# Two-layer hybrid trunk: SSD with attention, gated delta rule, FFN

A Trainium2 kernel in Tile, and a series of changes to it. Each change is traced through the code, then its result is given.

`run` norms the input `x`, then runs `even` (state-space heads plus attention), `ffn(0)`, `odd` (gated delta rule over eight key heads) and `ffn(1)`. Weights arrive through `piece` in 1024-column blocks, are split into high and low fp32r parts, and `mm3` adds three matmuls per k-tile into PSUM. PSUM is one `nrm` bank plus up to seven banks that each phase divides among named chains; `sm` takes a bank of the current chain, or `nrm` where the chain has none. In `prep`, six levels of a block inversion use the fp16 tiles `zb`, whose one half is rewritten per level while the other half holds the identity. The scheduler derives all semaphores from the reads and writes of each tile, and a tile waits for its slot until the readers of the slot's earlier tile are done.

## The inputs

The reference program's inputs, by name, type and shape:

~~~text
x: float32 [1, 256, 1024]
p: float32 [2, 1, 256, 256]
norm_mix: float32 [2, 1024]
norm_ffn: float32 [2, 1024]
norm_ple: float32 [2, 1024]
w_in_even: float32 [1, 1024, 4112]
moba_q_norm: float32 [1, 64]
moba_k_norm: float32 [1, 64]
ssm_conv_w: float32 [1, 4, 1536]
ssm_conv_b: float32 [1, 1536]
ssm_dt_bias: float32 [1, 16]
ssm_a_log: float32 [1, 16]
ssm_d: float32 [1, 16]
ssm_norm: float32 [1, 1024]
w_out_even: float32 [1, 1536, 1024]
w_in_odd: float32 [1, 1024, 6176]
gdn_conv_w: float32 [1, 4, 4096]
gdn_dt_bias: float32 [1, 16]
gdn_a_log: float32 [1, 16]
gdn_norm: float32 [1, 128]
w_out_odd: float32 [1, 2048, 1024]
ffn_w_gate: float32 [2, 1024, 2816]
ffn_w_up: float32 [2, 1024, 2816]
ffn_conv_w: float32 [2, 3, 2816]
ffn_conv_b: float32 [2, 2816]
ffn_w_down: float32 [2, 2816, 1024]
ple_w_proj: float32 [2, 256, 1024]
ple_w_gate: float32 [2, 1024, 1024]
~~~

## The kernel

This version passes the check below. Parts that the changes do not touch are left out, as marked.

~~~python
from contextlib import ExitStack, contextmanager
import concourse.bass as bass
import concourse.tile as tile
from concourse import mybir
from concourse._compat import with_exitstack
F32 = mybir.dt.float32
F32R = mybir.dt.float32r
F16 = mybir.dt.float16
I32 = mybir.dt.int32
AF = mybir.ActivationFunctionType
ALU = mybir.AluOpType
AX = mybir.AxisListType
PSUM = bass.MemoryType.PSUM
P = 128
BLK = 1024
WARM = 30
WO = 7
AHEAD = 80
T = 256
D = 1024
KD = D // P
DFF = 2816
NF = DFF // P
EPS = 1e-6
EVEN_IN = 4112
ODD_IN = 6176
STREAM = (D * EVEN_IN + 1536 * D + D * ODD_IN + 2048 * D
          + 2 * (3 * D * DFF + 256 * D + D * D))
PV = {}
# ... lines 30 to 35 left out
NPV = _n
CC = {}
# ... lines 38 to 42 left out
NCC = _n
class Trunk:
    def __init__(self, ctx, tc, stream, xT, pT, pv, tok, cst, out):
# ... lines 46 to 53 left out
        self.cpool = ep(tc.tile_pool(name="cpool", bufs=1))
        self.rawp = ep(tc.tile_pool(name="rawp", bufs=4))
        self.splp = ep(tc.tile_pool(name="splp", bufs=4))
        self.smallp = ep(tc.tile_pool(name="smallp", bufs=3))
        self.chain = ""
        self.nrm = ep(tc.tile_pool(name="nrm", bufs=1, space=PSUM))
        warm = self.cpool.tile([P, 1], F32, tag="warm", name="warm")
        nc.vector.memset(warm, 0.0)
        nc.scalar.activation(warm, warm, AF.Exp)
        zt = self.cpool.tile([P, 256], F16, tag="zt", name="zt")
        nc.vector.memset(zt, 0.0)
        pz = self.nrm.tile([P, 512], F32, tag="nrm", name="pwarm")
        for _ in range(WARM):
            nc.tensor.matmul(pz[:, :T], zt[:, :P], zt, start=True, stop=True)
        self.pv = self.cpool.tile([P, NPV], F32, tag="pv", name="pv")
        nc.scalar.dma_start(self.pv, pv)
        xs = self.cpool.tile([P, KD, T], F32, tag="x", name="x")
# ... lines 71 to 73 left out
        self.tok = self.cpool.tile([P, 64], F32, tag="tok", name="tok")
        self.cst = self.cpool.tile([P, NCC], F32, tag="cst", name="cst")
        self.cst_src, self.tok_src = cst, tok
        self.pT = pT
        self.ones = self.cpool.tile([P, 1], F32, tag="ones", name="ones")
        nc.gpsimd.memset(self.ones, 1.0)
        self.ident = self.c("ident")
        self.id16 = self.cpool.tile([P, P], F16, tag="id16", name="id16")
        self.zb = [[self.cpool.tile([P, 4, P], F16, tag=f"zb{s}_{l}", name=f"zb{s}_{l}") for l in range(6)]
                   for s in range(1)]
    def c(self, name):
        o, w = CC[name]
        return self.cst[:, o:o + w]
    def v(self, name, i=0):
        o, _ = PV[name]
        return self.pv[:, o + i:o + i + 1]
    def uid(self, s):
        self.n += 1
        return f"{s}_{self.n}"
    @contextmanager
    def psum(self, **banks):
        assert sum(banks.values()) <= 7
        with self.tc.tile_pool(name=self.uid("psum"), bufs=1, space=PSUM) as pool:
            self.psp, self.banks = pool, banks
            yield
    def acc(self, s="acc"):
        return self.psp.tile([P, 512], F32, tag="acc", name=self.uid(s), bufs=self.banks["acc"])
    def sm(self, s="sm"):
        if self.chain in self.banks:
            return self.psp.tile([P, 512], F32, tag=self.chain, name=self.uid(s), bufs=self.banks[self.chain])
        return self.nrm.tile([P, 512], F32, tag="nrm", name=self.uid(s))
    def small(self, n, s="st", dt=F32):
        return self.smallp.tile([P, n], dt, tag=f"st{self.chain}{n}", name=self.uid(s), bufs=16 if n < 16 else 6)
    @contextmanager
    def on(self, chain):
        was, self.chain = self.chain, chain
        yield
        self.chain = was
    def piece(self, blocks, lo=None):
# ... lines 113 to 123 left out
        for g, cols in groups:
            raw = self.rawp.tile([P, BLK], F32, tag="raw", name=self.uid("raw"))
# ... lines 126 to 129 left out
            hi = self.splp.tile([P, BLK], F32R, tag="whi", name=self.uid("whi"))
            lo_ = self.splp.tile([P, BLK], F32R, tag="wlo", name=self.uid("wlo"))
# ... lines 132 to 142 left out
    def lo_engine(self, share):
        self.pshare += self.share if share is None else share
        if self.pshare >= 1.0:
            self.pshare -= 1.0
            return self.nc.gpsimd
        return self.nc.vector
    def mm3(self, out, w, a, start=True, stop=True):
        nc = self.nc
        n = len(a)
        for k in range(n):
            wh, wl = w[0][:, k], w[1][:, k]
            ah, al = a[k]
            nc.tensor.matmul(out, wh, ah, start=start and k == 0, stop=False)
            nc.tensor.matmul(out, wh, al, start=False, stop=False)
            nc.tensor.matmul(out, wl, ah, start=False, stop=stop and k == n - 1)
    def rsqrt(self, src, n, dst=None):
# ... lines 159 to 173 left out
        return y
    def split(self, src, hi, lo, scale=None):
        nc = self.nc
        if scale is None:
            nc.scalar.activation(hi, src, AF.Copy)
            nc.vector.tensor_tensor(lo, src, hi.bitcast(F32), op=ALU.subtract)
        else:
            nc.scalar.activation(hi, src, AF.Copy, scale=scale)
            nc.vector.scalar_tensor_tensor(out=lo, in0=src, scalar=scale, in1=hi.bitcast(F32),
                                           op0=ALU.mult, op1=ALU.subtract)
    def norm_begin(self, gain, pool=None):
        self.ngain, self.npool = gain, pool or self.cpool
        self.nss = None
        self.a = [None] * KD
    def norm_tile(self, m, late=False):
        nc = self.nc
        if m == KD - 1 and not late:
            self.norm_square(m)
        xh = self.npool.tile([P, T], F32R, tag=f"xh{m}", name=self.uid("xh"), bufs=1)
        xl = self.npool.tile([P, T], F32R, tag=f"xl{m}", name=self.uid("xl"), bufs=1)
        self.split(self.x[m], xh, xl, self.v(self.ngain, m))
        self.a[m] = (xh, xl)
        if m < KD - 1 and not late:
            self.norm_square(m)
    def norm_square(self, m, eng=None):
        nc = self.nc
        sq = self.smallp.tile([P, T], F32, tag="nsq", name=self.uid("nsq"), bufs=3)
        nc.scalar.activation(sq, self.x[m], AF.Square)
        if m == KD - 1:
            self.nlast = sq
        elif m == 0:
            self.nss = sq
        else:
            s = self.smallp.tile([P, T], F32, tag="nss", name=self.uid("nss"), bufs=2)
            (eng or nc.gpsimd).tensor_tensor(s, self.nss, sq, op=ALU.add)
            self.nss = s
    def norm_end(self):
        nc = self.nc
        ps = self.sm("nps")
        for c in range(2):
            nc.tensor.matmul(ps[:, c:c + 1], self.nss[:, c * P:(c + 1) * P], self.ones, start=True, stop=False)
            nc.tensor.matmul(ps[:, c:c + 1], self.nlast[:, c * P:(c + 1) * P], self.ones, start=False, stop=True)
        t = self.small(2)
        nc.vector.tensor_scalar(out=t, in0=ps[:, 0:2], scalar1=1.0 / D, scalar2=EPS, op0=ALU.mult, op1=ALU.add)
        r = self.cpool.tile([P, 2], F32, tag="rtok", name=self.uid("rtok"), bufs=2)
        self.rsqrt(t, 2, r)
        self.r = r
        self.R = self.cpool.tile([P, T], F32, tag="Rrep", name=self.uid("Rrep"), bufs=2)
        self.replicate(r, 2, self.R)
    def replicate(self, r, n, dst=None):
        nc = self.nc
        ps = self.sm("rep")
        for c in range(n):
            nc.tensor.transpose(ps[:, c * P:(c + 1) * P], r[:, c:c + 1].to_broadcast([P, P]), self.ident)
        if dst is None:
            return ps
        nc.scalar.activation(dst, ps[:, :n * P], AF.Copy)
        return dst
    def ffn(self, i, nxt):
        nc, tc = self.nc, self.tc
        with self.psum(acc=7), tc.tile_pool(name=f"ffn{i}", bufs=3) as fp:
            ys = []
            for f in range(NF):
                wg, wu = self.piece([("ffn_w_gate", i, 0, KD, f * P, P), ("ffn_w_up", i, 0, KD, f * P, P)])
                pg, pu = self.acc("pg"), self.acc("pu")
                self.mm3(pg[:, :T], wg, self.a)
                self.mm3(pu[:, :T], wu, self.a)
                g = fp.tile([P, T], F32, tag="g", name=self.uid("g"))
                nc.vector.tensor_tensor(g, pg[:, :T], self.R, op=ALU.mult)
                cw = lambda t: self.v(f"fcw{i}", f * 3 + t)
                h = fp.tile([P, T], F32, tag="h", name=self.uid("h"))
                nc.scalar.activation(h, g, AF.Identity, scale=cw(2), bias=self.v(f"fcb{i}", f))
                for s in (1, 2):
                    nc.vector.scalar_tensor_tensor(out=h[:, s:], in0=g[:, :T - s], scalar=cw(2 - s), in1=h[:, s:],
                                                   op0=ALU.mult, op1=ALU.add)
                sl = fp.tile([P, T], F32, tag="sl", name=self.uid("sl"))
                nc.scalar.activation(sl, h, AF.Silu)
                y = fp.tile([P, T], F32, tag="y", name=self.uid("y"))
                nc.vector.tensor_tensor(y, sl, pu[:, :T], op=ALU.mult)
                yh = fp.tile([P, T], F32R, tag=f"yh{f}", name=self.uid("yh"), bufs=1)
                yl = fp.tile([P, T], F32R, tag=f"yl{f}", name=self.uid("yl"), bufs=1)
                self.split(y, yh, yl)
                ys.append((yh, yl))
            self.norm_begin(f"ple{i}", fp)
            Rf = self.R
            for m in range(KD):
# ... lines 260 to 263 left out
                d = fp.tile([P, T], F32, tag="pleg", name=self.uid("d"), bufs=4)
# ... lines 265 to 270 left out
    def ple_proj(self, i, pool):
        nc = self.nc
        raw = self.rawp.tile([P, BLK], F32, tag="raw", name=self.uid("raw"))
        nc.sync.dma_start(raw[:, :2 * T], self.pT[:, i].rearrange("p k t -> p (k t)"))
        ph = self.splp.tile([P, BLK], F32R, tag="whi", name=self.uid("ph"))
        pl = self.splp.tile([P, BLK], F32R, tag="wlo", name=self.uid("pl"))
# ... lines 277 to 280 left out
        for m in range(KD):
            ps = self.acc("pp")
            self.mm3(ps[:, :T], ws[m], pa)
            t = pool.tile([P, T], F32, tag=f"pp{m}", name=self.uid("pp"), bufs=1)
            nc.scalar.activation(t, ps[:, :T], AF.Copy, scale=0.5)
            self.pp.append(t)
    def ple(self, i, nxt, pool):
# ... lines 288 to 291 left out
        for m0 in range(0, KD, 2):
            ws = self.piece([("ple_w_gate", i, 0, KD, (m0 + j) * P, P) for j in range(2)])
            for j in range(2):
# ... lines 295 to 297 left out
                g = pool.tile([P, T], F32, tag="pleg", name=self.uid("pleg"), bufs=4)
# ... lines 299 to 308 left out
    def conv4(self, pool, ps, w, b=None):
        nc = self.nc
        g = pool.tile([P, T], F32, tag="cg", name=self.uid("cg"), bufs=3)
        nc.vector.tensor_tensor(g, ps, self.R, op=ALU.mult)
        h = pool.tile([P, T], F32, tag="chh", name=self.uid("chh"), bufs=2)
        if b is None:
            nc.scalar.activation(h, g, AF.Copy, scale=w(3))
        else:
            nc.scalar.activation(h, g, AF.Identity, scale=w(3), bias=b)
        for s in (1, 2, 3):
            nc.vector.scalar_tensor_tensor(out=h[:, s:], in0=g[:, :T - s], scalar=w(3 - s), in1=h[:, s:],
                                           op0=ALU.mult, op1=ALU.add)
        return h
    def silu2(self, h, pool, dst):
        nc = self.nc
        t = pool.tile([P, T], F32, tag="cg", name=self.uid("cth"), bufs=3)
        nc.scalar.activation(t, h, AF.Tanh, scale=0.5)
        nc.vector.scalar_tensor_tensor(out=dst, in0=t, scalar=1.0, in1=h, op0=ALU.add, op1=ALU.mult)
        return dst
    def softplus(self, x, n, dst):
        nc = self.nc
        V = nc.vector
        ab, e, den, z, z2 = (self.small(n) for _ in range(5))
        V.scalar_tensor_tensor(out=ab, in0=x, scalar=-1.0, in1=x, op0=ALU.mult, op1=ALU.max)
        nc.scalar.activation(e, ab, AF.Exp, scale=-1.0)
        V.tensor_scalar(out=den, in0=e, scalar1=2.0, scalar2=None, op0=ALU.add)
        V.reciprocal(den, den)
# ... lines 336 to 340 left out
            q2 = self.small(n)
            V.scalar_tensor_tensor(out=q2, in0=q, scalar=1.0 / d, in1=z2, op0=ALU.add, op1=ALU.mult)
            q = q2
        l = self.small(n)
        V.scalar_tensor_tensor(out=l, in0=q, scalar=1.0, in1=z, op0=ALU.add, op1=ALU.mult)
        m = self.small(n)
        V.tensor_scalar(out=m, in0=x, scalar1=0.0, scalar2=None, op0=ALU.max)
        V.scalar_tensor_tensor(out=dst, in0=l, scalar=2.0, in1=m, op0=ALU.mult, op1=ALU.add)
        return dst
    def rowdram(self, col):
        nc = self.nc
        ps = self.sm("rowps")
        nc.tensor.transpose(ps[:32, :P], col, self.ident)
        rs = self.smallp.tile([32, P], F32, tag="rowsb", name=self.uid("rowsb"), bufs=1)
        nc.scalar.activation(rs, ps[:32, :P], AF.Copy)
        dr = self.dramp.tile([32, P], F32, tag=self.uid("rowdr"), name=self.uid("rowdr"))
        nc.scalar.dma_start(dr, rs)
        return dr
    def even(self):
        nc, tc = self.nc, self.tc
        with self.psum(acc=3, ssd=2, att=2), tc.tile_pool(name="even", bufs=2) as mp:
            self._even(mp)
    def _even(self, mp):
        nc = self.nc
        V, G, A, PE = nc.vector, nc.gpsimd, nc.scalar, nc.tensor
        W = "w_in_even"
        KEEP = lambda shape, tag, dt=F32: mp.tile(shape, dt, tag=tag, name=self.uid(tag), bufs=1)
        upper, upper8, ident = self.c("upper"), self.c("upper8"), self.ident
        wdt, = self.piece([(W, 0, 0, KD, 4096, 16)])
        pdt = self.acc("pdt")
# ... lines 371 to 382 left out
        dts = KEEP([16, T], "dts")
        A.activation(dts, pdt[:16, :T], AF.Copy)
        ps = self.sm("dtT")
        for c in range(2):
            PE.transpose(ps[:, c * 16:(c + 1) * 16], dts[:, c * P:(c + 1) * P], ident[:16, :16])
        dtr = KEEP([P, 32], "dtr")
        for c in range(2):
            V.scalar_tensor_tensor(out=dtr[:, c * 16:(c + 1) * 16], in0=ps[:, c * 16:(c + 1) * 16],
                                   scalar=self.r[:, c:c + 1], in1=self.tok[:, 0:16], op0=ALU.mult, op1=ALU.add)
        dt = KEEP([P, 32], "dt")
        self.softplus(dtr, 32, dt)
        ea = KEEP([P, 16], "ea")
        A.activation(ea, self.tok[:, 16:32], AF.Exp)
        dta = KEEP([P, 2, 16], "dta")
        V.scalar_tensor_tensor(out=dta, in0=dt.rearrange("p (c h) -> p c h", c=2), scalar=-1.0,
                               in1=ea.unsqueeze(1).to_broadcast([P, 2, 16]), op0=ALU.mult, op1=ALU.mult)
        pac = self.sm("pac")
        PE.matmul(pac[:, :32], upper, dta.rearrange("p c h -> p (c h)"), start=True, stop=True)
        ac = KEEP([P, 32], "ac")
        V.tensor_copy(ac, pac[:, :32])
        rdr = self.rowdram(ac)
        last = KEEP([P, 16], "last")
        nc.scalar.dma_start(last, rdr[0:16, P - 1:P].rearrange("h t -> (h t)").partition_broadcast(P))
        cross = KEEP([P, 16], "cross")
        V.tensor_tensor(cross, ac[:, 0:16], last, op=ALU.subtract)
        A.activation(self.id16, ident, AF.Copy)
        for t in self.zb[0]:
            G.tensor_copy(t, self.id16.unsqueeze(1).to_broadcast([P, 4, P]))
        sw = lambda t: (lambda j: self.v("scw", t * 4 + j))
        feat = {}
        def xbc(tiles):
            ws = [wbc[t] if t in wbc else self.piece([(W, 0, 0, KD, 2560 + t * P, P)])[0] for t in tiles]
            for w, t in zip(ws, tiles):
                ps = self.acc("pxbc")
                self.mm3(ps[:, :T], w, self.a)
                h = self.conv4(mp, ps[:, :T], sw(t), self.v("scb", t))
                feat[t] = self.silu2(h, mp, KEEP([P, T], f"xbc{t}"))
        zt = {}
        def zproj(m):
            w, = self.piece([(W, 0, 0, KD, 1536 + m * P, P)])
            ps = self.acc("pz")
            self.mm3(ps[:, :T], w, self.a)
            z = mp.tile([P, T], F32, tag="z", name=self.uid("z"), bufs=3)
            V.tensor_tensor(z, ps[:, :T], self.R, op=ALU.mult)
            self.silu2(z, mp, z)
            zt[m] = z
        xbc([8, 10])
# ... lines 430 to 433 left out
        for g in range(2):
            B, C = feat[8 + g], feat[10 + g]
            ps = self.sm("pG")
            PE.matmul(ps[:, 0:T], B[:, 0:P], C, start=True, stop=True)
            PE.matmul(ps[:, T:T + P], B[:, P:T], C[:, P:T], start=True, stop=True)
            t = KEEP([P, 3, P], f"gm{g}")
            V.tensor_tensor(t[:, 0], ps[:, 0:P], upper8, op=ALU.mult)
            A.activation(t[:, 1], ps[:, P:T], AF.Copy, scale=0.125)
            V.tensor_tensor(t[:, 2], ps[:, T:T + P], upper8, op=ALU.mult)
            gm.append(t)
        dhalf = KEEP([P, 8], "dhalf")
        o = PV["sd"][0]
        V.tensor_scalar(out=dhalf, in0=self.pv[:, o:o + 8], scalar1=0.5, scalar2=None, op0=ALU.mult)
        ytiles = []
        def ssd(t):
            xf = feat[t]
            AC = mp.tile([P, 2, 2, P], F32, tag="AC", name=self.uid("AC"), bufs=3)
            for c in range(2):
                nc.scalar.dma_start(AC[:, c], rdr[c * 16 + 2 * t:c * 16 + 2 * t + 2].rearrange("h t -> (h t)")
                                    .partition_broadcast(P))
            ps = self.sm("pxT")
            for c in range(2):
                PE.transpose(ps[:, c * P:(c + 1) * P], xf[:, c * P:(c + 1) * P], ident)
            xd = mp.tile([P, 2, 2, 64], F32, tag="xd", name=self.uid("xd"))
            dtb = dt.rearrange("p (c h) -> p c h", c=2)[:, :, 2 * t:2 * t + 2]
            V.tensor_tensor(xd, ps[:, :T].rearrange("p (c h d) -> p c h d", c=2, h=2),
                            dtb.unsqueeze(3).to_broadcast([P, 2, 2, 64]), op=ALU.mult)
            py = self.sm("pyT")
            for e in range(2):
                h = 2 * t + e
                E = mp.tile([P, 3, P], F32, tag="E", name=self.uid("E"), bufs=3)
                A.activation(E[:, 0], AC[:, 0, e], AF.Relu, scale=-1.0, bias=ac[:, h:h + 1])
                A.activation(E[:, 1], AC[:, 1, e], AF.Relu, scale=-1.0, bias=cross[:, h:h + 1])
                A.activation(E[:, 2], AC[:, 1, e], AF.Relu, scale=-1.0, bias=ac[:, 16 + h:17 + h])
                A.activation(E, E, AF.Exp, scale=-1.0)
                V.tensor_tensor(E, E, gm[t // 4], op=ALU.mult)
                rows = slice(e * 64, e * 64 + 64)
                PE.matmul(py[rows, 0:T], xd[:, 0, e], E[:, 0:2], start=True, stop=False)
                PE.matmul(py[rows, P:T], xd[:, 1, e], E[:, 2], start=False, stop=True)
            y = xf
            V.scalar_tensor_tensor(out=y, in0=xf, scalar=dhalf[:, t:t + 1], in1=py[:, :T], op0=ALU.mult, op1=ALU.add)
            ytiles.append(y)
        gqk = KEEP([P, 1], "gqk")
        V.tensor_tensor(gqk, self.v("gq"), self.v("gk"), op=ALU.mult)
        bones = self.c("bones")
        qT, kT = [], []
        with self.on("att"):
            pss = self.sm("pss")
        def qk(which, m0):
            ws = self.piece([(W, 0, 0, KD, which * 512 + m * P, P) for m in (m0, m0 + 1)])
            for j in range(2):
# ... lines 485 to 488 left out
                if which == 0:
                    A.activation(t, ps[:, :T], AF.Copy)
                    qT.append(t)
                else:
                    A.activation(t, ps[:, :T], AF.Copy, scale=gqk)
                    kT.append(t)
                sq = self.smallp.tile([P, T], F32, tag="nsq", name=self.uid("sqk"), bufs=3)
# ... lines 496 to 499 left out
        for t0, (which, m0) in zip(range(0, 8, 2), ((1, 0), (1, 2), (0, 0), (0, 2))):
            xbc([t0, t0 + 1])
            qk(which, m0)
            with self.on("ssd"):
                ssd(t0)
                ssd(t0 + 1)
# ... lines 506 to 509 left out
        V.scalar_tensor_tensor(out=tss, in0=pss[:, :32].rearrange("p (c h) -> p c h", c=2), scalar=1.0 / 64,
                               in1=rr.unsqueeze(2).to_broadcast([P, 2, 16]), op0=ALU.mult, op1=ALU.mult)
        V.tensor_scalar(out=tss, in0=tss, scalar1=EPS, scalar2=None, op0=ALU.add)
        rn = self.rsqrt(tss.rearrange("p c h -> p (c h)"), 32)
        V.tensor_tensor(rqk, rn.rearrange("p (c h) -> p c h", c=2),
                        self.r.unsqueeze(2).to_broadcast([P, 2, 16]), op=ALU.mult)
        rq = KEEP([P, 2, 8], "rq")
        V.tensor_tensor(rq, rqk[:, :, 0:8], self.c("islope").unsqueeze(1).to_broadcast([P, 2, 8]), op=ALU.mult)
        for m in range(4):
            self.chain = "att"
            rkb = mp.tile([P, 2, 2, 64], F32, tag="xd", name=self.uid("rkb"))
# ... lines 521 to 540 left out
        def attend(hp):
            po = self.nrm.tile([P, 512], F32, tag="nrm", name=self.uid("po"))
            for e in range(2):
# ... lines 544 to 551 left out
                s = mp.tile([P, 384], F32, tag="s", name=self.uid("s"), bufs=3)
# ... lines 553 to 568 left out
                pT = mp.tile([P, 384], F32, tag="pT", name=self.uid("pT"), bufs=2)
# ... lines 570 to 582 left out
        for g in range(2):
            zss = None
            for m0 in (4 * g, 4 * g + 2):
                for m in (m0, m0 + 1):
# ... lines 587 to 590 left out
                    sq = self.smallp.tile([P, T], F32, tag="nsq", name=self.uid("zsq"), bufs=3)
# ... lines 592 to 594 left out
                    else:
                        s2 = self.smallp.tile([P, T], F32, tag="nss", name=self.uid("zss"), bufs=2)
# ... lines 597 to 626 left out
    def odd(self):
        with self.psum(acc=3, core=1, prep0=2, prep1=1), self.tc.tile_pool(name="odd", bufs=2) as mp:
            self._odd(mp)
    def _odd(self, mp):
        nc = self.nc
        V, G, A, PE = nc.vector, nc.gpsimd, nc.scalar, nc.tensor
        W = "w_in_odd"
        KEEP = lambda shape, tag, dt=F32: mp.tile(shape, dt, tag=tag, name=self.uid(tag), bufs=1)
        TL = lambda shape, tag, dt=F32, bufs=2: mp.tile(shape, dt, tag=tag, name=self.uid(tag), bufs=bufs)
        upper, slow, ident = self.c("upper"), self.c("slow"), self.ident
        bc = lambda ap, n: ap.unsqueeze(1).to_broadcast([P, n, ap.shape[1]])
        id16 = self.id16
        nid = KEEP([P, P], "nid", F16)
        V.tensor_scalar(out=nid, in0=ident, scalar1=-1.0, scalar2=None, op0=ALU.mult)
        sm16 = KEEP([P, P], "sm16", F16)
        V.tensor_copy(sm16, self.c("sm1"))
        zb = self.zb
        nh = KEEP([P, 1], "nh")
        V.tensor_scalar(out=nh, in0=self.v("gnorm"), scalar1=0.5, scalar2=None, op0=ALU.mult)
# ... lines 646 to 648 left out
        abS = KEEP([32, T], "abS")
        A.activation(abS, pab[:32, :T], AF.Copy)
        ps = self.sm("abT")
        for c in range(2):
            PE.transpose(ps[:, c * 32:(c + 1) * 32], abS[:, c * P:(c + 1) * P], ident[:32, :32])
        ab = KEEP([P, 2, 32], "ab")
        nr = KEEP([P, 2], "nr")
# ... lines 656 to 664 left out
        beta = KEEP([P, 32], "beta")
        A.activation(beta, nlb, AF.Exp, scale=-1.0)
        ea = KEEP([P, 16], "eag")
        A.activation(ea, self.tok[:, 48:64], AF.Exp)
        gg = KEEP([P, 2, 16], "gg")
        V.scalar_tensor_tensor(out=gg, in0=sp.rearrange("p (c h) -> p c h", c=2), scalar=-1.0,
                               in1=ea.unsqueeze(1).to_broadcast([P, 2, 16]), op0=ALU.mult, op1=ALU.mult)
        pg = self.sm("pgc")
        PE.matmul(pg[:, :32], upper, gg.rearrange("p c h -> p (c h)"), start=True, stop=True)
        gc = KEEP([P, 32], "gc")
        V.tensor_copy(gc, pg[:, :32])
        ngc = KEEP([P, 32], "ngc")
        V.tensor_scalar(out=ngc, in0=gc, scalar1=-1.0, scalar2=None, op0=ALU.mult)
        rdr = self.rowdram(gc)
        gl = KEEP([P, 16], "gl")
        nc.scalar.dma_start(gl, rdr[0:16, P - 1:P].rearrange("h t -> (h t)").partition_broadcast(P))
        hb = KEEP([P, 32], "hb")
        V.tensor_scalar(out=hb, in0=beta, scalar1=0.5, scalar2=None, op0=ALU.mult)
        kd = KEEP([P, 16], "kd")
        V.tensor_tensor(kd, gl, gc[:, 0:16], op=ALU.subtract)
        V.tensor_scalar(out=kd, in0=kd, scalar1=0.0, scalar2=None, op0=ALU.min)
        A.activation(kd, kd, AF.Exp)
        nbg = KEEP([P, 16], "nbg")
        A.activation(nbg, gc[:, 16:32], AF.Exp)
        neg = KEEP([P, 16], "neg")
        V.tensor_scalar(out=neg, in0=nbg, scalar1=-1.0, scalar2=None, op0=ALU.mult)
        cw = lambda t: (lambda j: self.v("gcw", t * 4 + j))
        ao = []
        def conv_tile(w, t, dst):
            ps = self.acc("pgd")
            self.mm3(ps[:, :T], w, self.a)
            h = self.conv4(mp, ps[:, :T], cw(t))
            return self.silu2(h, mp, dst)
        def prep(kh):
            wk, wq = self.piece([(W, 0, 0, KD, 1024 + kh * P, P), (W, 0, 0, KD, kh * P, P)])
            k2 = conv_tile(wk, 8 + kh, TL([P, T], "k2", bufs=3))
            q2 = conv_tile(wq, kh, TL([P, T], "q2"))
            ps = self.sm("pkq")
            ss = self.small(4)
            kt = TL([P, 2, P], "kt", bufs=3)
            for i, s in enumerate((k2, q2)):
                for c in range(2):
                    o = 2 * i + c
                    PE.transpose(ps[:, o * P:(o + 1) * P], s[:, c * P:(c + 1) * P], ident)
                    sq = TL([P, P], "psq")
                    A.activation(sq, ps[:, o * P:(o + 1) * P], AF.Square, accum_out=ss[:, o:o + 1])
            for e in range(2):
                A.activation(kt[:, e], ps[:, :P], AF.Copy, scale=kd[:, 2 * kh + e:2 * kh + e + 1])
            t = self.small(4)
            V.tensor_scalar(out=t, in0=ss, scalar1=4 * EPS, scalar2=None, op0=ALU.add)
            rkq = TL([P, 4], "rkq")
            self.rsqrt(t, 4, rkq)
            cs = TL([P, 3, 4], "cs", bufs=3)
            hh = 2 * kh
            rows = lambda ap: ap.rearrange("p (c h) -> p c h", c=2)[:, :, hh:hh + 2]
            c2 = lambda i: cs[:, i].rearrange("p (c e) -> p c e", e=2)
            b2 = lambda ap: ap.unsqueeze(2).to_broadcast([P, 2, 2])
            V.tensor_tensor(c2(0), rows(hb), b2(rkq[:, 0:2]), op=ALU.mult)
            V.scalar_tensor_tensor(out=c2(1), in0=c2(0), scalar=2.0, in1=b2(rkq[:, 0:2]), op0=ALU.mult, op1=ALU.mult)
            V.tensor_tensor(cs[:, 2, 0:2], cs[:, 1, 2:4], neg[:, hh:hh + 2], op=ALU.mult)
            sq_ = TL([P, 2], "sqs", bufs=3)
            V.tensor_scalar(out=sq_, in0=rkq[:, 2:4], scalar1=128 ** -0.5, scalar2=None, op0=ALU.mult)
            pk = self.sm("pkk")
            for c in range(2):
                cl = slice(c * P, (c + 1) * P)
                PE.matmul(pk[:, c * P:(c + 1) * P], k2[:, cl], k2[:, cl], start=True, stop=True)
                PE.matmul(pk[:, T + c * P:T + (c + 1) * P], k2[:, cl], q2[:, cl], start=True, stop=True)
            kk = KEEP([P, 2, P], "kk")
            qk = KEEP([P, 2, P], "qk")
            V.tensor_tensor(kk, pk[:, :T].rearrange("p (c t) -> p c t", c=2), bc(slow, 2), op=ALU.mult)
            V.tensor_tensor(qk, pk[:, T:].rearrange("p (c t) -> p c t", c=2), bc(upper, 2), op=ALU.mult)
            GC = KEEP([P, 4, P], "GC")
            for c in range(2):
                hh = c * 16 + 2 * kh
                nc.scalar.dma_start(GC[:, 2 * c:2 * c + 2],
                                    rdr[hh:hh + 2].rearrange("h t -> (h t)").partition_broadcast(P))
            Dn = TL([P, 4, P], "Dn")
            L32 = TL([P, 4, P], "L32")
            Pm = TL([P, 4, P], "Pm", bufs=3)
            qd = TL([P, 2, P], "qd", bufs=3)
            A.activation(qd, GC[:, 2:4], AF.Exp)
            G.tensor_tensor(qd, qd, q2[:, P:T].unsqueeze(1).to_broadcast([P, 2, P]), op=ALU.mult)
            for c in range(2):
                for e in range(2):
                    hh = c * 16 + 2 * kh + e
                    A.activation(Dn[:, 2 * c + e], GC[:, 2 * c + e], AF.Abs, bias=ngc[:, hh:hh + 1])
            A.activation(Dn, Dn, AF.Exp, scale=-1.0)
            for c in range(2):
                for e in range(2):
                    i = 2 * c + e
                    V.scalar_tensor_tensor(out=L32[:, i], in0=Dn[:, i], scalar=cs[:, 1, i:i + 1],
                                           in1=kk[:, c], op0=ALU.mult, op1=ALU.mult)
            G.tensor_tensor(L32, L32, bc(ident, 4), op=ALU.add)
            L16 = TL([P, 4, P], "L16", F16)
            A.activation(L16, L32, AF.Copy)
            Ll = TL([P, 4, P], "Ll", F16)
            T16 = TL([P, 4, P], "T16", F16)
            V.tensor_tensor(T16, L16, bc(sm16, 4), op=ALU.mult)
            S16 = TL([P, 4, P], "S16", F16)
            ps = self.sm("pS")
            for p in range(4):
                PE.matmul(ps[:, p * P:(p + 1) * P], T16[:, p], id16, start=True, stop=True)
            A.activation(S16.rearrange("p a t -> p (a t)"), ps, AF.Copy)
            for l in range(6):
                b = 2 << l
                half = lambda ap, s: ap.rearrange("p a (n s b) -> p a n s b", s=2, b=b)[:, :, :, s]
                half1 = lambda t, p, s: t[:, p].rearrange("p (n s b) -> p n s b", s=2, b=b)[:, :, s]
                Z = zb[0][l]
                py = self.sm("pY")
                for p in range(4):
                    PE.matmul(py[:, p * 64:(p + 1) * 64], L16[:, p], half1(S16, p, 1), start=True, stop=True)
                o = CC["zm"][0] + l * 64
                zm = self.cst[:, o:o + 64].rearrange("p (n b) -> p n b", b=b)
                for p in range(0, 4, 4):
                    V.tensor_tensor(half(Z, 1), py[:, :T].rearrange("p (a n b) -> p a n b", a=4, b=b),
                                    zm.unsqueeze(1).to_broadcast([P, 4, 64 // b, b]), op=ALU.mult)
                pst = self.sm("pST")
                for p in range(4):
                    PE.matmul(pst[:, p * 64:(p + 1) * 64], T16[:, p], half1(Z, p, 1), start=True, stop=True)
                if l < 5:
                    for p in range(4):
                        PE.matmul(pst[:, T + p * 64:T + (p + 1) * 64], Z[:, p], half1(T16, p, 0), start=True, stop=True)
                A.activation(half(S16, 1), pst[:, :T].rearrange("p (a n b) -> p a n b", a=4, b=b), AF.Copy)
                if l < 5:
                    A.activation(half(T16, 0), pst[:, T:].rearrange("p (a n b) -> p a n b", a=4, b=b), AF.Copy)
# ... lines 790 to 817 left out
        def vproj(kh, cs):
            ws = self.piece([(W, 0, 0, KD, 2048 + (2 * kh + e) * P, P) for e in range(2)])
            bv = TL([P, 2, 2, P], "bv", bufs=3)
            for e in range(2):
                h = 2 * kh + e
                v2 = conv_tile(ws[e], 16 + h, TL([P, T], "v2"))
                ps = self.sm("pvT")
                for c in range(2):
                    PE.transpose(ps[:, c * P:(c + 1) * P], v2[:, c * P:(c + 1) * P], ident)
                for c in range(2):
                    A.activation(bv[:, c, e], ps[:, c * P:(c + 1) * P], AF.Copy, scale=cs[:, 0, 2 * c + e:2 * c + e + 1])
            return bv
# ... lines 830 to 883 left out
        def zproj(kh):
            zs = []
            ws = self.piece([(W, 0, 0, KD, 4096 + (2 * kh + e) * P, P) for e in range(2)])
            for e in range(2):
                ps = self.acc("pz")
                self.mm3(ps[:, :T], ws[e], self.a)
                z = TL([P, T], "z", bufs=4)
                V.tensor_tensor(z, ps[:, :T], self.R, op=ALU.mult)
                self.silu2(z, mp, z)
                zs.append(z)
            return zs
        def gate(kh, oT, zs):
            for e in range(2):
                z = zs[e]
                V.tensor_tensor(z, z, oT[:, e * T:(e + 1) * T], op=ALU.mult)
                ah = KEEP([P, T], f"gh{(2 * kh + e) % 16}", F32R)
                al = KEEP([P, T], f"gl{(2 * kh + e) % 16}", F32R)
                self.split(z, ah, al, nh)
                ao.append((ah, al))
        def w_out(part):
            for m0 in range(0, KD, 2):
                ws = self.piece([("w_out_odd", 0, 8 * part, 8, (m0 + j) * P, P) for j in range(2)])
                for j in range(2):
                    ps = self.acc("pwo")
                    self.mm3(ps[:, :T], ws[j], ao[8 * part:8 * part + 8])
                    V.tensor_tensor(self.x[m0 + j], self.x[m0 + j], ps[:, :T], op=ALU.add)
                    if part == 1:
                        self.norm_tile(m0 + j)
        st, bv = {}, {}
        def prep_on(kh):
            with self.on(f"prep{kh % 2}"):
                st[kh] = prep(kh)
        zs = {}
# ... lines 917 to 921 left out
        for kh in range(8):
            with self.on("core"):
                oT = core(kh, st.pop(kh), bv.pop(kh))
            gate(kh, oT, zs.pop(kh))
# ... lines 926 to 928 left out
                bv[kh + 1] = vproj(kh + 1, st[kh + 1][-1])
            if kh < 6:
                zs[kh + 2] = zproj(kh + 2)
            if kh == WO:
                w_out(0)
        self.norm_begin("ffn1")
        w_out(1)
        self.norm_end()
    def run(self):
        self.dramp = self.ctx.enter_context(self.tc.tile_pool(name="dramp", bufs=1, space=bass.MemoryType.DRAM))
        nc = self.nc
        self.norm_begin("mix0")
        for m in range(KD):
            self.norm_tile(m, late=True)
        self.even()
        self.ffn(0, "mix1")
        self.odd()
        self.ffn(1, None)
@with_exitstack
def tile_trunk(ctx, tc, stream, xT, pT, pv, tok, cst, out):
    t = Trunk(ctx, tc, stream, xT, pT, pv, tok, cst, out)
    t.run()
    assert t.off == STREAM
    return t.order
def _constants(np):
    i = np.arange(P)
    r, c = i[:, None], i[None, :]
    cst = np.zeros((P, NCC), np.float32)
    def put(name, a):
        o, w = CC[name]
        cst[:, o:o + w] = a
    put("ident", np.eye(P))
    put("upper", r <= c)
    put("upper8", 0.125 * (r <= c))
# ... lines 963 to 970 left out
    for l in range(6):
        b = 2 << l
        cols = [j for j in range(P) if (j // b) % 2 == 1]
        for n, j in enumerate(cols):
            blk = j // (2 * b) * 2 * b
            zm[blk + b:blk + 2 * b, l, n] = 1.0
# ... lines 977 to 979 left out
    put("bones", np.stack([i < 64, i >= 64], 1))
    return cst
def _layout(np, inp):
    f = lambda n: np.asarray(inp[n], dtype=np.float32)
# ... lines 984 to 986 left out
    def put(name, a):
        o, w = PV[name]
        pv[:, o:o + w] = a.reshape(P, w)
# ... lines 990 to 1003 left out
    put("gq", np.tile(f("moba_q_norm")[0], 2))
    put("gk", np.tile(f("moba_k_norm")[0], 2))
# ... lines 1006 to 1024 left out
def kernel(**inputs):
# ... lines 1026 to 1030 left out
    aps = {"stream": nc.dram_tensor("stream", (STREAM,), F32, kind="ExternalInput").ap()}
    for name, a in arrays.items():
        aps[name] = nc.dram_tensor(name, a.shape, F32, kind="ExternalInput").ap()
    out = nc.dram_tensor("out_0", (P, KD, T), F32, kind="ExternalOutput").ap()
# ... lines 1035 to 1041 left out
~~~

## The check

Each version is built for the chip and then run in the instruction-level simulator with its race detector on. The run must end, and the outputs must be finite and agree with the reference within bounds. A version can fail by a data race (a PSUM bank conflict among them), a semaphore race, a deadlock, NaN or inf, wrong values, a read of memory that it has not written, or a refusal by the build. The simulator fills memory that was never written with NaN and refuses most reads of bytes that still belong to an earlier tile. Tile gives a tile its slot at its first write; tiles of one tag take their slots in the order in which the code first writes them, while other ready work may be reordered; a deadlock over slots is found when the kernel is built.

## Change 1, to the kernel above

~~~diff
--- before.py
+++ after.py
@@ -347,15 +347,11 @@
         V.tensor_scalar(out=m, in0=x, scalar1=0.0, scalar2=None, op0=ALU.max)
         V.scalar_tensor_tensor(out=dst, in0=l, scalar=2.0, in1=m, op0=ALU.mult, op1=ALU.add)
         return dst
-    def rowdram(self, col):
-        nc = self.nc
-        ps = self.sm("rowps")
-        nc.tensor.transpose(ps[:32, :P], col, self.ident)
-        rs = self.smallp.tile([32, P], F32, tag="rowsb", name=self.uid("rowsb"), bufs=1)
-        nc.scalar.activation(rs, ps[:32, :P], AF.Copy)
-        dr = self.dramp.tile([32, P], F32, tag=self.uid("rowdr"), name=self.uid("rowdr"))
-        nc.scalar.dma_start(dr, rs)
-        return dr
+    def rows(self, cols):
+        ps = self.sm("rows")
+        for i, col in enumerate(cols):
+            self.nc.tensor.transpose(ps[:, i * P:(i + 1) * P], col.to_broadcast([P, P]), self.ident)
+        return ps.rearrange("p (n t) -> p n t", t=P)
     def even(self):
         nc, tc = self.nc, self.tc
         with self.psum(acc=3, ssd=2, att=2), tc.tile_pool(name="even", bufs=2) as mp:
@@ -398,16 +394,12 @@
                                in1=ea.unsqueeze(1).to_broadcast([P, 2, 16]), op0=ALU.mult, op1=ALU.mult)
         pac = self.sm("pac")
         PE.matmul(pac[:, :32], upper, dta.rearrange("p c h -> p (c h)"), start=True, stop=True)
+        PE.matmul(pac[:, 32:48], self.ones.to_broadcast([P, P]), dta[:, 0], start=True, stop=True)
         ac = KEEP([P, 32], "ac")
         V.tensor_copy(ac, pac[:, :32])
-        rdr = self.rowdram(ac)
-        last = KEEP([P, 16], "last")
-        nc.scalar.dma_start(last, rdr[0:16, P - 1:P].rearrange("h t -> (h t)").partition_broadcast(P))
         cross = KEEP([P, 16], "cross")
-        V.tensor_tensor(cross, ac[:, 0:16], last, op=ALU.subtract)
+        V.tensor_tensor(cross, ac[:, 0:16], pac[:, 32:48], op=ALU.subtract)
         A.activation(self.id16, ident, AF.Copy)
-        for t in self.zb[0]:
-            G.tensor_copy(t, self.id16.unsqueeze(1).to_broadcast([P, 4, P]))
         sw = lambda t: (lambda j: self.v("scw", t * 4 + j))
         feat = {}
         def xbc(tiles):
@@ -447,10 +439,8 @@
         ytiles = []
         def ssd(t):
             xf = feat[t]
-            AC = mp.tile([P, 2, 2, P], F32, tag="AC", name=self.uid("AC"), bufs=3)
-            for c in range(2):
-                nc.scalar.dma_start(AC[:, c], rdr[c * 16 + 2 * t:c * 16 + 2 * t + 2].rearrange("h t -> (h t)")
-                                    .partition_broadcast(P))
+            with self.on("att"):
+                AC = self.rows([ac[:, c * 16 + 2 * t + e:c * 16 + 2 * t + e + 1] for c in range(2) for e in range(2)])
             ps = self.sm("pxT")
             for c in range(2):
                 PE.transpose(ps[:, c * P:(c + 1) * P], xf[:, c * P:(c + 1) * P], ident)
@@ -462,9 +452,9 @@
             for e in range(2):
                 h = 2 * t + e
                 E = mp.tile([P, 3, P], F32, tag="E", name=self.uid("E"), bufs=3)
-                A.activation(E[:, 0], AC[:, 0, e], AF.Relu, scale=-1.0, bias=ac[:, h:h + 1])
-                A.activation(E[:, 1], AC[:, 1, e], AF.Relu, scale=-1.0, bias=cross[:, h:h + 1])
-                A.activation(E[:, 2], AC[:, 1, e], AF.Relu, scale=-1.0, bias=ac[:, 16 + h:17 + h])
+                A.activation(E[:, 0], AC[:, e], AF.Relu, scale=-1.0, bias=ac[:, h:h + 1])
+                A.activation(E[:, 1], AC[:, 2 + e], AF.Relu, scale=-1.0, bias=cross[:, h:h + 1])
+                A.activation(E[:, 2], AC[:, 2 + e], AF.Relu, scale=-1.0, bias=ac[:, 16 + h:17 + h])
                 A.activation(E, E, AF.Exp, scale=-1.0)
                 V.tensor_tensor(E, E, gm[t // 4], op=ALU.mult)
                 rows = slice(e * 64, e * 64 + 64)
@@ -671,17 +661,15 @@
                                in1=ea.unsqueeze(1).to_broadcast([P, 2, 16]), op0=ALU.mult, op1=ALU.mult)
         pg = self.sm("pgc")
         PE.matmul(pg[:, :32], upper, gg.rearrange("p c h -> p (c h)"), start=True, stop=True)
+        PE.matmul(pg[:, 32:48], self.ones.to_broadcast([P, P]), gg[:, 0], start=True, stop=True)
         gc = KEEP([P, 32], "gc")
         V.tensor_copy(gc, pg[:, :32])
         ngc = KEEP([P, 32], "ngc")
         V.tensor_scalar(out=ngc, in0=gc, scalar1=-1.0, scalar2=None, op0=ALU.mult)
-        rdr = self.rowdram(gc)
-        gl = KEEP([P, 16], "gl")
-        nc.scalar.dma_start(gl, rdr[0:16, P - 1:P].rearrange("h t -> (h t)").partition_broadcast(P))
         hb = KEEP([P, 32], "hb")
         V.tensor_scalar(out=hb, in0=beta, scalar1=0.5, scalar2=None, op0=ALU.mult)
         kd = KEEP([P, 16], "kd")
-        V.tensor_tensor(kd, gl, gc[:, 0:16], op=ALU.subtract)
+        V.tensor_tensor(kd, pg[:, 32:48], gc[:, 0:16], op=ALU.subtract)
         V.tensor_scalar(out=kd, in0=kd, scalar1=0.0, scalar2=None, op0=ALU.min)
         A.activation(kd, kd, AF.Exp)
         nbg = KEEP([P, 16], "nbg")
@@ -733,11 +721,8 @@
             qk = KEEP([P, 2, P], "qk")
             V.tensor_tensor(kk, pk[:, :T].rearrange("p (c t) -> p c t", c=2), bc(slow, 2), op=ALU.mult)
             V.tensor_tensor(qk, pk[:, T:].rearrange("p (c t) -> p c t", c=2), bc(upper, 2), op=ALU.mult)
-            GC = KEEP([P, 4, P], "GC")
-            for c in range(2):
-                hh = c * 16 + 2 * kh
-                nc.scalar.dma_start(GC[:, 2 * c:2 * c + 2],
-                                    rdr[hh:hh + 2].rearrange("h t -> (h t)").partition_broadcast(P))
+            with self.on(""):
+                GC = self.rows([gc[:, c * 16 + 2 * kh + e:c * 16 + 2 * kh + e + 1] for c in range(2) for e in range(2)])
             Dn = TL([P, 4, P], "Dn")
             L32 = TL([P, 4, P], "L32")
             Pm = TL([P, 4, P], "Pm", bufs=3)
@@ -935,7 +920,6 @@
         w_out(1)
         self.norm_end()
     def run(self):
-        self.dramp = self.ctx.enter_context(self.tc.tile_pool(name="dramp", bufs=1, space=bass.MemoryType.DRAM))
         nc = self.nc
         self.norm_begin("mix0")
         for m in range(KD):
~~~

The change replaces the `rowdram` round trip with PE broadcast transposes (`rows`) and ones-matmul column sums read straight from PSUM, and removes the identity copies into `self.zb[0]`. Two things are to be checked: whether every `zb` element that `Z[:, p]` feeds to a matmul in `prep` has been written before, and whether `AC` and `GC` get PSUM slots in `att` and `nrm` without a circular wait.

`Z = zb[0][l]` is a `[P, 4, P]` fp16 tile, and the deleted `G.tensor_copy` was the line that gave it all 128 columns of each `p`. The write that stays in the level loop is `V.tensor_tensor(half(Z, 1), ...)`. At `l = 0`, `b` is 2, so it covers columns 2, 3, 6, 7 and so on: 64 of 128. The first `pst` matmul reads `half1(Z, p, 1)`, exactly those. Because `l < 5`, the next group takes `Z[:, p]` as its stationary operand, all 128 columns, and columns 0, 1, 4, 5 and so on are unwritten.

The banks are in order. `pss` can hold one of the two `att` banks; `AC` uses the other, and its six `Relu` reads wait for no later `AC`. `GC` takes the single `nrm` bank, and its readers, one `Exp` and four `AF.Abs`, follow in the same `prep`.

The first `prep` therefore reads unwritten bytes of the level-0 `zb` tile. A chip would suffer too, since stale bytes would be multiplied into `T16`.

Verdict: it reads memory that it has not written, or goes out of bounds.

Result: the version read memory that it had not written, or went out of bounds.

~~~text
RuntimeError: Attempt to read data for sbuf tensor zb0_0_118 (id: 14) accessed memory that's partially uninitialized
~~~

## Change 2, to the kernel above

~~~diff
--- before.py
+++ after.py
@@ -247,7 +247,10 @@
                     nc.vector.scalar_tensor_tensor(out=h[:, s:], in0=g[:, :T - s], scalar=cw(2 - s), in1=h[:, s:],
                                                    op0=ALU.mult, op1=ALU.add)
                 sl = fp.tile([P, T], F32, tag="sl", name=self.uid("sl"))
-                nc.scalar.activation(sl, h, AF.Silu)
+                si = nc.scalar.activation(sl, h, AF.Silu)
+                if i == 0 and f < len(self.zb[0]):
+                    with tc.issue_after(si.ins):
+                        nc.scalar.activation(self.zb[0][f], self.ident.unsqueeze(1).to_broadcast([P, 4, P]), AF.Copy)
                 y = fp.tile([P, T], F32, tag="y", name=self.uid("y"))
                 nc.vector.tensor_tensor(y, sl, pu[:, :T], op=ALU.mult)
                 yh = fp.tile([P, T], F32R, tag=f"yh{f}", name=self.uid("yh"), bufs=1)
@@ -347,15 +350,11 @@
         V.tensor_scalar(out=m, in0=x, scalar1=0.0, scalar2=None, op0=ALU.max)
         V.scalar_tensor_tensor(out=dst, in0=l, scalar=2.0, in1=m, op0=ALU.mult, op1=ALU.add)
         return dst
-    def rowdram(self, col):
-        nc = self.nc
-        ps = self.sm("rowps")
-        nc.tensor.transpose(ps[:32, :P], col, self.ident)
-        rs = self.smallp.tile([32, P], F32, tag="rowsb", name=self.uid("rowsb"), bufs=1)
-        nc.scalar.activation(rs, ps[:32, :P], AF.Copy)
-        dr = self.dramp.tile([32, P], F32, tag=self.uid("rowdr"), name=self.uid("rowdr"))
-        nc.scalar.dma_start(dr, rs)
-        return dr
+    def rows(self, cols):
+        ps = self.sm("rows")
+        for i, col in enumerate(cols):
+            self.nc.tensor.transpose(ps[:, i * P:(i + 1) * P], col.to_broadcast([P, P]), self.ident)
+        return ps.rearrange("p (n t) -> p n t", t=P)
     def even(self):
         nc, tc = self.nc, self.tc
         with self.psum(acc=3, ssd=2, att=2), tc.tile_pool(name="even", bufs=2) as mp:
@@ -398,16 +397,12 @@
                                in1=ea.unsqueeze(1).to_broadcast([P, 2, 16]), op0=ALU.mult, op1=ALU.mult)
         pac = self.sm("pac")
         PE.matmul(pac[:, :32], upper, dta.rearrange("p c h -> p (c h)"), start=True, stop=True)
+        PE.matmul(pac[:, 32:48], self.ones.to_broadcast([P, P]), dta[:, 0], start=True, stop=True)
         ac = KEEP([P, 32], "ac")
         V.tensor_copy(ac, pac[:, :32])
-        rdr = self.rowdram(ac)
-        last = KEEP([P, 16], "last")
-        nc.scalar.dma_start(last, rdr[0:16, P - 1:P].rearrange("h t -> (h t)").partition_broadcast(P))
         cross = KEEP([P, 16], "cross")
-        V.tensor_tensor(cross, ac[:, 0:16], last, op=ALU.subtract)
+        V.tensor_tensor(cross, ac[:, 0:16], pac[:, 32:48], op=ALU.subtract)
         A.activation(self.id16, ident, AF.Copy)
-        for t in self.zb[0]:
-            G.tensor_copy(t, self.id16.unsqueeze(1).to_broadcast([P, 4, P]))
         sw = lambda t: (lambda j: self.v("scw", t * 4 + j))
         feat = {}
         def xbc(tiles):
@@ -447,10 +442,8 @@
         ytiles = []
         def ssd(t):
             xf = feat[t]
-            AC = mp.tile([P, 2, 2, P], F32, tag="AC", name=self.uid("AC"), bufs=3)
-            for c in range(2):
-                nc.scalar.dma_start(AC[:, c], rdr[c * 16 + 2 * t:c * 16 + 2 * t + 2].rearrange("h t -> (h t)")
-                                    .partition_broadcast(P))
+            with self.on("att"):
+                AC = self.rows([ac[:, c * 16 + 2 * t + e:c * 16 + 2 * t + e + 1] for c in range(2) for e in range(2)])
             ps = self.sm("pxT")
             for c in range(2):
                 PE.transpose(ps[:, c * P:(c + 1) * P], xf[:, c * P:(c + 1) * P], ident)
@@ -462,9 +455,9 @@
             for e in range(2):
                 h = 2 * t + e
                 E = mp.tile([P, 3, P], F32, tag="E", name=self.uid("E"), bufs=3)
-                A.activation(E[:, 0], AC[:, 0, e], AF.Relu, scale=-1.0, bias=ac[:, h:h + 1])
-                A.activation(E[:, 1], AC[:, 1, e], AF.Relu, scale=-1.0, bias=cross[:, h:h + 1])
-                A.activation(E[:, 2], AC[:, 1, e], AF.Relu, scale=-1.0, bias=ac[:, 16 + h:17 + h])
+                A.activation(E[:, 0], AC[:, e], AF.Relu, scale=-1.0, bias=ac[:, h:h + 1])
+                A.activation(E[:, 1], AC[:, 2 + e], AF.Relu, scale=-1.0, bias=cross[:, h:h + 1])
+                A.activation(E[:, 2], AC[:, 2 + e], AF.Relu, scale=-1.0, bias=ac[:, 16 + h:17 + h])
                 A.activation(E, E, AF.Exp, scale=-1.0)
                 V.tensor_tensor(E, E, gm[t // 4], op=ALU.mult)
                 rows = slice(e * 64, e * 64 + 64)
@@ -671,17 +664,15 @@
                                in1=ea.unsqueeze(1).to_broadcast([P, 2, 16]), op0=ALU.mult, op1=ALU.mult)
         pg = self.sm("pgc")
         PE.matmul(pg[:, :32], upper, gg.rearrange("p c h -> p (c h)"), start=True, stop=True)
+        PE.matmul(pg[:, 32:48], self.ones.to_broadcast([P, P]), gg[:, 0], start=True, stop=True)
         gc = KEEP([P, 32], "gc")
         V.tensor_copy(gc, pg[:, :32])
         ngc = KEEP([P, 32], "ngc")
         V.tensor_scalar(out=ngc, in0=gc, scalar1=-1.0, scalar2=None, op0=ALU.mult)
-        rdr = self.rowdram(gc)
-        gl = KEEP([P, 16], "gl")
-        nc.scalar.dma_start(gl, rdr[0:16, P - 1:P].rearrange("h t -> (h t)").partition_broadcast(P))
         hb = KEEP([P, 32], "hb")
         V.tensor_scalar(out=hb, in0=beta, scalar1=0.5, scalar2=None, op0=ALU.mult)
         kd = KEEP([P, 16], "kd")
-        V.tensor_tensor(kd, gl, gc[:, 0:16], op=ALU.subtract)
+        V.tensor_tensor(kd, pg[:, 32:48], gc[:, 0:16], op=ALU.subtract)
         V.tensor_scalar(out=kd, in0=kd, scalar1=0.0, scalar2=None, op0=ALU.min)
         A.activation(kd, kd, AF.Exp)
         nbg = KEEP([P, 16], "nbg")
@@ -733,11 +724,8 @@
             qk = KEEP([P, 2, P], "qk")
             V.tensor_tensor(kk, pk[:, :T].rearrange("p (c t) -> p c t", c=2), bc(slow, 2), op=ALU.mult)
             V.tensor_tensor(qk, pk[:, T:].rearrange("p (c t) -> p c t", c=2), bc(upper, 2), op=ALU.mult)
-            GC = KEEP([P, 4, P], "GC")
-            for c in range(2):
-                hh = c * 16 + 2 * kh
-                nc.scalar.dma_start(GC[:, 2 * c:2 * c + 2],
-                                    rdr[hh:hh + 2].rearrange("h t -> (h t)").partition_broadcast(P))
+            with self.on(""):
+                GC = self.rows([gc[:, c * 16 + 2 * kh + e:c * 16 + 2 * kh + e + 1] for c in range(2) for e in range(2)])
             Dn = TL([P, 4, P], "Dn")
             L32 = TL([P, 4, P], "L32")
             Pm = TL([P, 4, P], "Pm", bufs=3)
@@ -935,7 +923,6 @@
         w_out(1)
         self.norm_end()
     def run(self):
-        self.dramp = self.ctx.enter_context(self.tc.tile_pool(name="dramp", bufs=1, space=bass.MemoryType.DRAM))
         nc = self.nc
         self.norm_begin("mix0")
         for m in range(KD):
~~~

The change replaces `rowdram` with PE broadcast transposes and ones-matmul sums in PSUM, and moves the identity fill of `self.zb[0]` to ScalarE inside `ffn(0)`. Two things are to be checked: whether `AC` can rotate through the `att` banks while `pss` holds sums that are read after the loop, and whether all six `zb` tiles hold the full identity before `prep` reads `Z[:, p]`.

`self.psum(acc=3, ssd=2, att=2)` gives `att` two banks. `pss` is one tile that is read after the loop, so it keeps at most one of them. The eight `ssd` calls make eight `AC` tiles, each four transposes of 128 columns, which is one whole 2 KiB bank; a transpose into it touches no bit or byte of the bank of `pss`. Each `AC` is read by six `Relu` activations. Those need `ac` and `cross`, written before the loop, and one of three `E` slots, which the `py` matmuls of earlier heads free. No such step waits for a later `AC`, so one bank is enough for all eight in turn. `GC` takes the single `nrm` bank, which its one `Exp` and four `AF.Abs` reads in the same `prep` free.

`self.zb[0]` has six tiles, and `ffn(0)` runs `f` from 0 to 21, so `f` 0 to 5 fill one each. The source `self.ident.unsqueeze(1).to_broadcast([P, 4, P])` covers all 512 columns, and 0 and 1 are exact in fp16. `run` calls `self.ffn(0, "mix1")` before `self.odd()`, and the tracked dependency orders the fill before the reads. `prep` rewrites only `half(Z, 1)`, so `Z[:, p]` is fully written at every level.

Verdict: it passes the check.

Result: the version passed the check.

## Change 3, on top of change 2

~~~diff
--- before.py
+++ after.py
@@ -664,7 +664,6 @@
                                in1=ea.unsqueeze(1).to_broadcast([P, 2, 16]), op0=ALU.mult, op1=ALU.mult)
         pg = self.sm("pgc")
         PE.matmul(pg[:, :32], upper, gg.rearrange("p c h -> p (c h)"), start=True, stop=True)
-        PE.matmul(pg[:, 32:48], self.ones.to_broadcast([P, P]), gg[:, 0], start=True, stop=True)
         gc = KEEP([P, 32], "gc")
         V.tensor_copy(gc, pg[:, :32])
         ngc = KEEP([P, 32], "ngc")
~~~

The change removes from `_odd` the ones-matmul that targets `pg[:, 32:48]` and leaves the matmul into `pg[:, :32]`. Two things are to be checked: whether `gc` still receives all 32 cumulative columns from `pg[:, :32]`, and whether `pg[:, 32:48]` holds the column sums of `gg[:, 0]` when the `kd` subtraction reads it.

`PE.matmul(pg[:, :32], upper, ...)` has a moving operand of 2 × 16 = 32 columns, so it writes columns 0 to 31 of `pg` on all 128 partitions. `V.tensor_copy(gc, pg[:, :32])` reads just those, and `gc` is complete.

`V.tensor_tensor(kd, pg[:, 32:48], gc[:, 0:16], op=ALU.subtract)` stands unchanged from the version it starts from. The deleted matmul was what put the column sums of `gg[:, 0]` into columns 32 to 47, and between `pg = self.sm("pgc")` and the subtraction the matmul into columns 0 to 31 is the one write left. `pg` comes from the `nrm` pool, which has `bufs=1`. The same bank held `ps = self.sm("abT")`, whose two transposes wrote columns 0 to 31 and 32 to 63. The `start=True` of the remaining matmul removes no data: the Trainium skill's page on PSUM states that it clears the `has_written` bits of the bank and leaves the bytes.

The subtraction therefore reads bytes of `pg` that still belong to `abT`, and the read is refused. On a chip `kd` would be formed from transposed projections and scale `kt` wrongly.

Verdict: it reads memory that it has not written, or goes out of bounds.

Result: the version read memory that it had not written, or went out of bounds.

~~~text
RuntimeError: Attempt to read data for psum tensor pgc_1156_5664 (id: 184) accessed memory that's potentially conflicting with
  - abT_1135_5617 (line 104, id: 183)
~~~
